# A change to a kernel

A Trainium2 kernel in raw Bass. Each change is traced through the code before it is run; then its result is given, and at the end why.

## The inputs

From the reference program:

~~~python
D_MODEL = 1024
BATCH = 1
SEQ = 256
DEPTH = 2
CHUNK = 64
Q_BLOCK = 128
MEM_LEN = 256
GMLP_BLOCK = 128
A_GROUPS = 4
A_CH = 128
A_WIDTH = A_GROUPS * A_CH
B_HEADS = 4
B_HEAD_DIM = 128
B_WIDTH = B_HEADS * B_HEAD_DIM
C_HEADS = 4
C_QK_DIM = 64
C_V_DIM = 2 * C_QK_DIM
C_WIDTH = C_HEADS * C_V_DIM
D_GROUPS = 8
D_WIDTH = 512
CONV_W = 3
EVEN_IN = 2 * A_WIDTH + 3 * B_WIDTH + B_HEADS
ODD_IN = 2 * (2 * C_HEADS * C_QK_DIM) + C_WIDTH + 3 * D_WIDTH
EVEN_MIX = A_WIDTH + B_WIDTH
ODD_MIX = C_WIDTH + D_WIDTH
M_HEADS = 4
M_HEAD_DIM = D_MODEL // M_HEADS
D_FF = 2816
N_EXPERTS = 8
TOP_K = 2
D_FF_EXPERT = 3584
REL_BUCKETS = 32
REL_MAX_DIST = 128
EPS = 1e-6
N_EVEN = (DEPTH + 1) // 2
N_ODD = DEPTH // 2
HEAD_DIM = 128
RET_HEADS = D_MODEL // (2 * HEAD_DIM)
RET_DK = HEAD_DIM
RET_DV = HEAD_DIM
HGRN_HEADS = D_MODEL // (2 * HEAD_DIM)
HGRN_DK = HEAD_DIM
HGRN_DV = HEAD_DIM
RET_WIDTH = RET_HEADS * RET_DV
HGRN_WIDTH = HGRN_HEADS * HGRN_DV
RET_QK_W = RET_HEADS * RET_DK
def setup_inputs(seed=0):
    out = dict(first_inputs(seed))
    for name, value in second_inputs(seed + 1).items():
        if name != "x":
            out[name + "_2"] = value
    return out
def setup_inputs(seed=0):
    import zlib
    import numpy as np
    out = dict(_drawn_inputs(seed))
    spreads = {}
    factors = {'norm_mem_q': 3.057,
     'norm_mem_kv': 3.335,
     'diff_lambda_q1': 5.048,
     'ret_norm_w_2': 8.0,
     'hgrn_norm_w_2': 8.0,
     'hgrn_lb_logits_2': 8.0,
     'norm1_w_2': 5.809,
     'norm2_w_2': 6.62,
     'ada_b_2': 3.301,
     'conv_b_2': 34.26,
     'final_norm_w_2': 7.366}
    for name, (base, spread) in spreads.items():
        noise = np.random.default_rng([zlib.crc32(name.encode()), seed]).standard_normal(out[name].shape)
        drawn = base * np.exp(spread * noise) if base else spread * noise
        out[name] = __import__('jax').numpy.asarray(drawn.astype(out[name].dtype))
    for name, factor in factors.items():
        out[name] = (out[name] * factor).astype(out[name].dtype)
    return out
~~~

## The kernel

This version passes the check below. Parts that the changes do not touch are left out, as marked.

~~~python
from contextlib import ExitStack
import math
import numpy as np
import concourse.bass as bass
from concourse import mybir
ACT = mybir.ActivationFunctionType
ALU = mybir.AluOpType
F32 = mybir.dt.float32
F32R = mybir.dt.float32r
I32 = mybir.dt.int32
AX = mybir.AxisListType
P = 128
D = 1024
KB = D // P
# ... lines 15 to 21 left out
NE = 8
FE = 3584
FBE = FE // P
CAP = 128
# ... lines 26 to 53 left out
NSWAP = 2048
# ... lines 55 to 87 left out
    before = len(units)
# ... lines 89 to 107 left out
def shape_constants():
# ... lines 109 to 126 left out
    late = np.zeros((P, NSWAP), np.float32)
# ... lines 128 to 130 left out
    put(late, LATE, "rot", rot)
    inv = (np.float32(10000.0) ** (-np.arange(0, P, 2, dtype=np.float32) / np.float32(P))).astype(np.float32)
    ang = (np.arange(S, dtype=np.float32)[None, :] * np.concatenate([inv, inv])[:, None]).astype(np.float32)
    put(late, LATE, "cos", np.cos(ang))
    put(late, LATE, "sin", np.sin(ang))
    gam = 1 - 2.0 ** (-5 - np.arange(H))
    gap = np.arange(S)[None, None, :] - i[:, None, None]
    put(late, LATE, "decay", np.where(gap >= 0, gam[None, :, None] ** np.maximum(gap, 0), 0))
    put(late, LATE, "restart", np.broadcast_to(np.arange(S) % CHUNK != 0, (P, S)))
# ... lines 140 to 145 left out
    return c, early, late, np.concatenate(masks, 1).astype(np.float32), onehot
# ... lines 147 to 158 left out
    def bank(self, key, i=0):
# ... lines 160 to 174 left out
def build(nc, w, out):
    ctx = ExitStack()
    with ctx:
        def sb(name, shape, dt=F32):
            return ctx.enter_context(nc.sbuf_tensor(name, shape, dt))
        def sem(name):
            return ctx.enter_context(nc.semaphore(name))
        def sb_both(name, shape):
            with nc.sbuf_tensor(name, shape, F32) as plain:
                pass
            return plain, sb(name + "_r", shape, F32R)
        const = sb("const", [P, NCONST])
        cols = sb("cols", [P, NCOLS])
        swap, swap_r = sb_both("swap", [P, NSWAP])
        lmask = sb("lmask", [P, 8 * P])
        ring, ring_r = zip(*(sb_both(f"ring{i}", [P, 4096]) for i in range(MSLOT)))
        xT = sb("xT", [P, KB, S])
        xn, xn_r = sb_both("xn", [P, KB, S])
        XH = sb("XH", [P, KB, S], F32R)
        mhat, mhat_r = sb_both("mhat", [P, KB, S])
        c_act = sb("c_act", [P, D])
        Z, Z_r = sb_both("Z", [P, 11 * 1024])
# ... lines 197 to 203 stand in the diff
        cnt_i = sb("cnt_i", [P, 1], I32)
        line = sb("line", [H, SPAN])
        bank = [ctx.enter_context(nc.psum_tensor(f"bank{i}", [P, 512], F32)) for i in range(8)]
        line_dram = nc.dram_tensor("rel_line", (H, SPAN), F32, kind="Internal")
        def cst(name):
            o, n = CONST[name]
            return const[:, o:o + n]
        def col(name, i, n=1):
            o = COLS[name][0] + i
            return cols[:, o:o + n]
        def swp(where, name):
            o, n = where[name]
            return swap[:, o:o + n]
        ident, ones, eps = cst("ident"), cst("ones"), cst("eps")
# ... lines 218 to 236 left out
        lg, selr, comb, pos = (tny(16).rearrange("p (t e) -> p t e", t=2) for _ in range(4))
# ... lines 238 to 254 left out
        cols_in = sem("cols_in")
        first_in = [sem(f"first_in{i}") for i in range(2)]
        early_in = sem("early_in")
        x_in = [sem(f"x_in{i}") for i in range(2)]
        lmask_in = sem("lmask_in")
        c_in = sem("c_in")
        wf_in = sem("wf_in")
        mem_in = sem("mem_in")
        swap_in = sem("swap_in")
        hot_in = sem("hot_in")
        line_out = sem("line_out")
        tile_in = sem("tile_in")
        out_done = sem("out_done")
        PER = dict(sq=8, sqa=1, rc=1, hrc=1, xn=8, xh=8, xl=0, mh=8, ml=8, fa=1, fb=1, fc=1, wf=1, wfh=1, vsq=1, vss=1, vrm=1, vn=1, ya=4, ws0=1,
# ... lines 269 to 275 stand in the diff
            inst -= sum(i < inst for i in ABSENT.get(name, ()))
            eng.wait_ge(sems[name], PER[name] * inst + k)
        SPLIT = {k: i for i, k in enumerate(("f", "f.out", "m0.q", "m0.out", "ffn0", "o", "o.out", "m1.q", "m1.out", "b0",
                                             "b0.out", "ffn1", "b1", "b1.out", "ffn2"))}
        low_base, n = {}, 0
        for key in SPLIT:
            low_base[key] = n
            n += {"f.out": 4, "m0.out": 0, "m1.out": 0}.get(key, KB)
        chain = {"dc": 0, "ac": 0}
        def link(eng, ins, name):
            chain[name] += 1
            ins.then_inc(sems[name], 1)
            eng.wait_ge(sems[name], chain[name])
        def moe_sems(tag):
            return {k: sem(f"moe{tag}_{k}") for k in
                    ("sel", "selc", "gat", "gev", "glo", "tr", "tev", "hi", "lo", "used", "silu", "h", "ht", "hev", "hlo",
                     "yev", "ylo", "sc", "scd")}
        M1, M2 = moe_sems(1), moe_sems(2)
# ... lines 294 to 311 left out
        for nm, j in units:
# ... lines 313 to 316 left out
            for q in range(2 if last_down else 4):
# ... lines 318 to 324 left out
                elif nm.endswith(".gu") or nm.endswith(".d") or nm in TOKEN_MAJOR:
                    wu_count += 1
                    release.append(("wu", wu_count))
# ... lines 328 to 360 left out
        for k, n in (("rl", 1), ("nrm6", 1), ("hm", 4), ("rp", 1)):
# ... lines 362 to 364 left out
        LAST_BANK = (4, 5, 6, 7)
# ... lines 366 to 377 left out
            for n in range(2):
                G.at[f"b{l}.hg", 2 + n] = G.at[f"b{l}.hg{2 + n}", 0]
            for n in range(4):
                G.at[f"b{l}.res", 4 + n] = G.at[f"b{l}.res4", n]
            plan_ffn(l + 1, 9 + 2 * l)
        G.plan("nrm12", 1)
        G.plan("spread12", 1)
        xnb = lambda kb: xn[:, kb, :]
        xnf = xn[:, :, :].rearrange("p b s -> p (b s)")
        mhf = mhat[:, :, :].rearrange("p b s -> p (b s)")
        h_raw = Z[:, FB * S:2 * FB * S].rearrange("p (f s) -> p f s", f=FB)
        h_hi = Z_r[:, 0:FB * S].rearrange("p (f s) -> p f s", f=FB)
        h_lo = Z_r[:, FB * S:2 * FB * S].rearrange("p (f s) -> p f s", f=FB)
        mn_hi = Z_r[:, 0:2048].rearrange("p (kb s) -> p kb s", kb=KB)
# ... lines 392 to 402 stand in the diff
        w_hi = [mhf_r[:, 0:1024], mhf_r[:, 1024:2048], Z_r[:, 9 * 1024:10 * 1024], Z_r[:, 10 * 1024:11 * 1024]]
        def P4(ap):
            return ap.rearrange("p (h t k) -> p h t k", h=H, t=2)
        SM = {0: ("f.S", P4(zs(5, 2))), 1: ("m0.S", P4(zs(8, 2))), 2: ("o.SA", P4(zs(4, 2))), 3: ("o.SB", P4(zs(8, 2))),
              4: ("m1.S", P4(zs(8, 2)))}
        PV = {0: ("f", P4(zs(7, 2)), SM[0][1]), 1: ("m0", P4(zs(0, 2)), SM[1][1]),
              2: ("o", P4(zs(0, 2)), SM[3][1]), 3: ("m1", P4(zs(0, 2)), SM[4][1])}
        BM = P4(zs(6, 2))
        tileR = zs(10).rearrange("p (h k) -> p h k", h=H)
        def quarter(u, q, ring=ring):
            return ring[moe_slot[u % MSLOT]][:, 1024 * q:1024 * (q + 1)]
        def wh(Q):
            return ring_r[NSLOT][:, 1024 * (Q % 4):1024 * (Q % 4 + 1)]
        def raw(Q, ring=ring):
# ... lines 417 to 423 left out
        def wait_quarter_used(eng, Q):
            key, n = release[Q]
            if key == "wu":
                eng.wait_ge(sems["wu"], n)
# ... lines 428 to 444 left out
        def wait_src(eng, i, kb):
# ... lines 446 to 454 left out
            elif i == 8:
                eng.wait_ge(M1["scd"], 4 * NE + kb // 2 + 2)
        @block.sync
        def _(sp):
            sp.dma_start(xT[:, 0:4, :], w["xT"][:, 0:4, :]).then_inc(x_in[0], 16)
            sp.dma_start(xT[:, 4:8, :], w["xT"][:, 4:8, :]).then_inc(x_in[1], 16)
            sp.dma_start(const[:, 0:NFIRST], w["const"][:, 0:NFIRST]).then_inc(const_in, 16)
            for k in range(2):
                a = slice(1024 * k, 1024 * (k + 1))
                sp.dma_start(ring[slot_of(0)][:, a], w["stream"][0, :, a]).then_inc(first_in[k], 16)
            sp.dma_start(cols[:, :], w["cols"]).then_inc(cols_in, 16)
            sp.dma_start(ring[slot_of(0)][:, 2048:4096], w["stream"][0, :, 2048:4096]).then_inc(w_full[slot_of(0)], 16)
            sp.sem_inc(w_full[slot_of(0)], 16)
            sp.dma_start(const[:, NFIRST:], w["const"][:, NFIRST:]).then_inc(const_late_in, 16)
            def load(i):
                nm, j = units[i]
                if NSLOT <= i < U_MOE or i >= U_MOE + NSLOT:
                    wait_slot_used(sp, i - NSLOT)
                elif i >= U_MOE:
                    sp.wait_ge(M1["used"], 4 * ((NE - 1) * NU + 2 * MSLOT + i - U_MOE + 1))
                half = 1024 if nm.endswith(".d") and j == FB // 4 else 2048
                for k in range(2):
                    a = slice(half * k, half * (k + 1))
                    sp.dma_start(ring[slot_of(i)][:, a], w["stream"][i, :, a]).then_inc(w_full[slot_of(i)], 16)
            def expert_unit(e, j, full):
                s = moe_slot[j % MSLOT]
                for k in range(2):
                    a = slice(2048 * k, 2048 * (k + 1))
                    sp.dma_start(ring[s][:, a], w["experts"][bass.ds(e, 1), j, :, a].rearrange(
                        "o p c -> (o p) c")).then_inc(full[s], 16)
            def rest_of_expert(it, e, m, full):
                for j in range(MSLOT, 21):
                    sp.wait_ge(m["used"], (it * NU + j - MSLOT + 1) * 4)
                    sp.sem_inc(slot_cleared, 1)
                    expert_unit(e, j, full)
            def experts(it0, m, full, first):
# ... lines 491 to 493 left out
                with sp.Fori(0, NE - 1) as e:
                    rest_of_expert(e + it0, e, m, full)
                    for j in range(MSLOT):
                        sp.wait_ge(m["used"], ((e + it0) * NU + NU - MSLOT + j + 1) * 4)
                        sp.sem_inc(slot_cleared, 1)
                        expert_unit(e + 1, j, full)
                rest_of_expert(it0 + NE - 1, NE - 1, m, full)
            sp.dma_start(zs(7), w["w_f"].rearrange("p kb c -> p (kb c)")).then_inc(wf_in, 16)
            load(1)
            sp.dma_start(zs(10)[0:32, 0:SPAN], w["onehot"]).then_inc(hot_in, 16)
            sp.dma_start(mhat[:, :, :], w["memT"]).then_inc(mem_in, 16)
            sp.dma_start(swap[:, :], w["early"]).then_inc(early_in, 16)
            for i in range(2, NSLOT):
                load(i)
            sp.dma_start(lmask[:, :], w["lmask"]).then_inc(lmask_in, 16)
            sp.dma_start(c_act[:, :], w["c"]).then_inc(c_in, 16)
            for i in range(NSLOT, U_MOE):
                load(i)
# ... lines 512 to 518 stand in the diff
                for r in range(PASSES - 1):
# ... lines 520 to 525 stand in the diff
                W(sp, "xn", 12, kb + 1)
                sp.dma_start(out[:, kb, :], xn[:, kb, :]).then_inc(out_done, 16)
            sp.wait_ge(out_done, 16 * KB)
        @block.gpsimd
        def _(pool):
            pool.memset(sg[:, 0, :], 0.0).then_inc(sems["sgz"], 1)
            W(pool, "sgz", 0)
            pool.wait_ge(early_in, 16)
            pool.memset(swp(EARLY, "w_s").rearrange("p (g i) -> p g i", g=H)[CHUNK:P, :, 0:CHUNK], 0.0)\
                .then_inc(sems["ws0"], 1)
        @block.tensor
        def _(pe):
            def products(dst, a_hi, a_lo, b_hi, b_lo, first, last):
                pe.matmul(dst, a_hi, b_hi, start=first, stop=False)
                pe.matmul(dst, a_hi, b_lo, start=False, stop=False)
                return pe.matmul(dst, a_lo, b_hi, start=False, stop=last)
            def weights(nm, j, q):
                Q = first_quarter[nm, j] + q
                pe.wait_ge(sems["wlo"], Q + 1)
                return wh(Q), raw(Q, ring_r)
            def used(mm, nm, j, q):
                key, n = release[first_quarter[nm, j] + q]
                if key == "wu":
                    mm.then_inc(sems["wu"], 1)
            def block_products(dst, hi, lo, x_hi, x_lo, have_hi, have_lo, order=range(KB)):
                for n, kb in enumerate(order):
                    a = slice(kb * P, (kb + 1) * P)
                    have_hi(kb)
                    pe.matmul(dst, hi[:, a], x_hi(kb), start=(n == 0), stop=False)
                    pe.matmul(dst, lo[:, a], x_hi(kb), start=False, stop=False)
                for n, kb in enumerate(order):
                    have_lo(kb)
                    mm = pe.matmul(dst, hi[:, kb * P:(kb + 1) * P], x_lo(kb), start=False, stop=(n == KB - 1))
                return mm
            def two_blocks(dsts, ws, x_hi, x_lo, have_hi, have_lo, one_bank=False):
                for kb in range(KB):
                    a = slice(kb * P, (kb + 1) * P)
# ... lines 563 to 580 left out
            def proj_f(nm, j, key, x_hi=xh, x_lo=xl, have=(ready, ready), order=range(KB), between=None, paired=False):
                if paired:
# ... lines 583 to 585 left out
                    done = two_blocks([bank[G.bank(key, 4 * j + m)][:, 0:S] for m in range(2)], ws, x_hi, x_lo, *have)
                    for m in range(2):
                        G.filled(done[m], key, 4 * j + m)
                for m in range(2 if paired else 0, 4):
# ... lines 590 to 594 left out
                    have_hi, have_lo = have if m == 0 else (ready, ready)
                    G.filled(block_products(bank[G.bank(key, i)][:, 0:S], hi, lo, x_hi, x_lo, have_hi, have_lo, order),
                             key, i)
            def proj_in_two(nm, key, have, order, between):
                have_hi, have_lo = have
                for half in range(2):
                    for m in range(4):
# ... lines 602 to 605 left out
                        dst = bank[G.bank(key, m)][:, 0:S]
                        for kb in order[4 * half:4 * half + 4]:
                            a = slice(kb * P, (kb + 1) * P)
                            if m == 0:
                                have_hi(kb)
                            pe.matmul(dst, hi[:, a], xh(kb), start=(kb == order[0]), stop=False)
                            pe.matmul(dst, lo[:, a], xh(kb), start=False, stop=False)
                        for kb in order[4 * half:4 * half + 4]:
                            if m == 0:
                                have_lo(kb)
                            mm = pe.matmul(dst, hi[:, kb * P:(kb + 1) * P], xl(kb), start=False, stop=(kb == order[-1]))
                        if half:
                            G.filled(mm, key, m)
            def proj_t(nm, j, x_hi=xh, x_lo=xl, between=None):
                for q in range(4):
# ... lines 621 to 623 left out
                    for k in range(2):
                        kb = 2 * q + k
                        c = slice(k * 512, (k + 1) * 512)
                        for t in range(NT):
                            a = slice(t * P, (t + 1) * P)
                            if kb == 0:
                                G.wait_free(pe, nm, 2 * j + t)
                            dst = bank[G.bank(nm, 2 * j + t)][:, :]
                            mm = products(dst, x_hi(kb)[:, a], x_lo(kb)[:, a], hi[:, c], lo[:, c], kb == 0, kb == KB - 1)
# ... lines 633 to 703 left out
            def ffn(i, ni, inst):
# ... lines 705 to 725 left out
                def out_products(d, f, hi, lo):
                    dst = bank[G.bank(key, d // 2)][:, (d % 2) * S:(d % 2 + 1) * S]
                    a = slice(d * P, (d + 1) * P)
                    pe.matmul(dst, hi[:, a], h_hi[:, f, :], start=(f == 0 and d % 2 == 0), stop=False,
                              skip_group_check=True)
                    pe.matmul(dst, lo[:, a], h_hi[:, f, :], start=False, stop=False, skip_group_check=True)
                    return pe.matmul(dst, hi[:, a], h_lo[:, f, :], start=False, stop=(f == FB - 1 and d % 2 == 1),
# ... lines 733 to 750 left out
            proj_f("f.q", 0, "f.q", have=split_ready("f"), paired=True)
            G.wait_free(pe, "f.f")
            W(pe, "wf", 0)
            dst = bank[G.bank("f.f")][:, 0:S]
            for kb in range(KB):
                mm = products(dst, wf_hi[:, kb * P:(kb + 1) * P], wf_lo[:, kb * P:(kb + 1) * P], xh(kb), xl(kb), kb == 0, kb == KB - 1)
# ... lines 757 to 798 left out
            have = (lambda kb: W(pe, "xh", n, kb + 1),
                    lambda kb: W(pe, "xl", 0, low_base["f.out"] + kb + 1) if kb < 4
                    else G.wait_drained(pe, "f.pv", kb - 4))
            for j in range(2):
                proj_f("f.out", j, "f.res", have=have if j == 0 else (ready, ready))
            def mem_attention(l, ni, smi, pvi):
# ... lines 805 to 810 left out
                for j in range(2):
                    proj_f(f"m{l}.q", j, f"m{l}.q", have=split_ready(f"m{l}.q") if j == 0 else (ready, ready))
# ... lines 813 to 841 left out
                have = (lambda kb: W(pe, "xh", SPLIT[f"m{l}.out"], kb + 1),
                        lambda kb: G.wait_drained(pe, f"m{l}.pv", kb // 2))
                for j in range(2):
                    proj_f(f"m{l}.out", j, f"m{l}.res", have=have if j == 0 else (ready, ready))
# ... lines 846 to 848 left out
            proj_f("o.q", 0, "o.q", have=split_ready("o"), paired=True)
# ... lines 850 to 889 left out
            def router_transposes(i):
                g, t = divmod(i, 2)
                G.wait_free(pe, "hm", i)
                for k in range(4):
                    mm = pe.transpose(bank[G.bank("hm", i)][:, k * P:(k + 1) * P],
                                      xg[:, 4 * g + k, t * P:(t + 1) * P], ident)
                G.filled(mm, "hm", i)
# ... lines 897 to 899 left out
            norm_sums(6)
            G.filled(router_rows(KB - 1), "rl")
            for i in range(3):
                router_transposes(i)
            G.wait_drained(pe, "nrm6")
            keep_busy("nrm6", 1)
            W(pe, "r1", 0)
            G.wait_free(pe, "rp")
            rp = bank[G.bank("rp")]
            pe.matmul(rp[:, 0:NE], cst("before"), selr[:, 0, :], start=True, stop=True)
            pe.matmul(rp[:, NE:2 * NE], cst("before"), selr[:, 1, :], start=True, stop=False)
            pe.matmul(rp[:, NE:2 * NE], ones, selr[:, 0, :], start=False, stop=True)
            pe.matmul(rp[:, 2 * NE:3 * NE], ones, selr[:, 0, :], start=True, stop=False)
            G.filled(pe.matmul(rp[:, 2 * NE:3 * NE], ones, selr[:, 1, :], start=False, stop=True), "rp")
# ... lines 914 to 920 stand in the diff
                        have(kb)
                    for t in range(2):
                        mm = pe.matmul(bank[4 + kb // 4][:, (kb % 4) * CAP:(kb % 4 + 1) * CAP],
                                       hm[:, t, kb * P:(kb + 1) * P], sel_t[:, t, :], start=(t == 0), stop=(t == 1))
                    if kb % 4 == 3:
                        mm.then_inc(m["gat"], 1)
            def hidden_transposes(it, j, m):
                pe.wait_ge(m["h"], it * NGU + j + 1)
                if j >= 2:
                    pe.wait_ge(m["hlo"], it * NGU + j - 1)
                for k in range(2):
                    mm = pe.transpose(bank[4 + j % 2][:, k * CAP:(k + 1) * CAP], sg[0:CAP, j % 2, k * P:(k + 1) * P],
                                      ident[0:CAP, 0:CAP])
                mm.then_inc(m["ht"], 1)
            def scatter(it, m, groups):
# ... lines 936 to 938 left out
                for g in groups:
                    pe.wait_ge(m["scd"], it * 4 + 1 + max(g - 1, 0))
                    for k in range(2):
                        d = 2 * g + k
                        dst = bank[6 + g % 2][:, k * S:(k + 1) * S]
                        pe.matmul(dst, y_hi[:, d * P:(d + 1) * P], selT, start=True, stop=False)
                        mm = pe.matmul(dst, y_lo[:, d * P:(d + 1) * P], selT, start=False, stop=True)
                    mm.then_inc(m["sc"], 1)
            def moe(it, m, ahead):
                pe.wait_ge(m["glo"], it * 2 + 2)
                for j in range(NGU):
                    for q in range(4):
                        pe.wait_ge(m["lo"], (it * NU + j) * 4 + q + 1)
                        lo, hi = quarter(j, q, ring_r), w_hi[q]
                        for k in range(2):
                            kb = 2 * q + k
                            a = slice(kb * CAP, (kb + 1) * CAP)
                            c = slice(k * 512, (k + 1) * 512)
# ... lines 957 to 963 left out
                    if j == 4:
                        pe.wait_ge(m["scd"], it * 4 + 4)
                        pe.wait_ge(m["selc"], it + 1)
                        for t in range(2):
                            pe.transpose(bank[6][0:CAP, t * P:(t + 1) * P], sel_t[:, t, :], ident)
                        for t in range(2):
                            mm = pe.matmul(bank[6][0:CAP, S:S + 1], sel_t[:, t, :], share[:, t:t + 1], start=(t == 0), stop=(t == 1))
                        mm.then_inc(m["tr"], 1)
                for j in range(7):
                    pe.wait_ge(m["hlo"], it * NGU + 2 * j + 2)
                    for q in range(4):
                        fb = 4 * j + q
                        a = slice(fb * CAP, (fb + 1) * CAP)
                        pe.wait_ge(m["lo"], (it * NU + NGU + j) * 4 + q + 1)
                        lo, hi = quarter(NGU + j, q, ring_r), w_hi[q]
                        for h in range(2):
                            c = slice(h * 512, (h + 1) * 512)
                            mm = products(bank[2 + h][0:CAP, :], HE_hi[:, a], HE_lo[:, a], hi[:, c], lo[:, c],
                                          fb == 0, fb == FBE - 1)
                        mm.then_inc(m["used"], 1)
                    if j == 0:
                        hidden_transposes(it, NGU - 1, m)
                    if j == 3 and ahead:
                        pe.wait_ge(m["hlo"], it * NGU + NGU)
                        gather(it + 1, m)
            def have_tokens(kb):
                if kb % 4 == 0:
# ... lines 991 to 997 stand in the diff
            moe(NE - 1, M1, False)
            with pe.If(most > CAP):
                n = NE * (PASSES - 1)
                with pe.Fori(0, PASSES - 1) as r:
                    with pe.Fori(0, NE) as e:
                        gather(r * NE + e, M2)
                        moe(r * NE + e, M2, False)
                pe.wait_ge(M2["tev"], n + 1)
                pe.wait_ge(M2["yev"], 2 * n + 2)
                pe.wait_ge(M2["ylo"], 2 * n + 2)
                pe.wait_ge(M2["scd"], 4 * n + 1)
            pe.wait_ge(M1["tev"], NE + 1)
            pe.wait_ge(M1["scd"], 4 * NE + 1)
            pe.wait_ge(M1["yev"], 2 * NE + 2)
            for g in range(4):
                if g % 2 == 0:
                    pe.wait_ge(M1["ylo"], 2 * NE + 1 + g // 2)
                for k in range(2):
                    d = 2 * g + k
                    dst = bank[LAST_BANK[g]][:, k * S:(k + 1) * S]
                    pe.matmul(dst, y_hi[:, d * P:(d + 1) * P], selT, start=True, stop=False)
                    mm = pe.matmul(dst, y_lo[:, d * P:(d + 1) * P], selT, start=False, stop=True)
                mm.then_inc(M1["sc"], 1)
# ... lines 1021 to 1042 left out
            pe.wait_ge(swap_in, 16)
            for l in range(2):
# ... lines 1045 to 1047 left out
                proj_f(f"b{l}.hf", 0, f"b{l}.hf", have=split_ready(f"b{l}"), paired=True)
# ... lines 1049 to 1067 left out
                def level(lv):
                    key = f"b{l}.lv{lv}"
                    if lv == 0:
                        W(pe, "kq", l)
# ... lines 1072 to 1134 left out
        def _(act):
            at = [0]
            def prep(n=1):
                for Q in range(at[0], at[0] + n):
# ... lines 1139 to 1143 left out
                    if Q_MOE <= Q < Q_MOE + 4:
                        act.wait_ge(M1["used"], 4 * NU * NE)
                    elif Q >= 4:
                        wait_quarter_used(act, Q - 4)
                    act.activation(wh(Q), raw(Q), ACT.Copy).then_inc(sems["whi"], 1)
# ... lines 1149 to 1158 left out
            def sqrt_table():
                link(act, act.activation(early_root, eps, ACT.Sqrt), "ac")
# ... lines 1161 to 1164 left out
            def split_x(i, base=None, kbs=range(KB)):
                for kb in kbs:
                    W(act, "xn", i, kb + 1)
                    if base is None:
                        ins = act.activation(XH[:, kb, :], xnb(kb), ACT.Copy)
# ... lines 1170 to 1172 left out
            def split_rows(src, b0, ready):
                for b in range(4):
                    ready(b)
                    act.activation(XH[:, b0 + b, :], fm(src)[:, b, :], ACT.Copy).then_inc(sems["xh"], 1)
            def mem_high(l):
                for kb in range(KB):
                    act.activation(mn_hi[:, kb, :], mhat[:, kb, :], ACT.Copy, scale=col("norm_mem_kv", 8 * l + kb))\
                        .then_inc(sems["mh"], 1)
            def evac(key, i, dst, func=ACT.Copy, scale=1.0, width=S, off=0):
                G.wait_full(act, key, i)
                G.drained(act.activation(dst, bank[G.bank(key, i)][:, off:off + width], func, scale=scale), key, i)
# ... lines 1184 to 1206 left out
            link(act, act.activation(early_root, xT[:, 0, 0:1], ACT.Sqrt, scale=0.0, bias=1.0), "ac")
# ... lines 1208 to 1215 left out
            act.activation(wf_hi, zs(7), ACT.Copy).then_inc(sems["wfh"], 1)
# ... lines 1217 to 1222 left out
            link(act, act.activation(f2, f1, ACT.Abs), "ac")
            link(act, act.activation(f2, f2, ACT.Exp, scale=-1.0), "ac")
# ... lines 1225 to 1247 left out
            for h in range(H):
                G.wait_full(act, "f.pv", h)
                act.activation(XH[:, 4 + h, :], bank[G.bank("f.pv", h)][:, 0:S], ACT.Copy).then_inc(sems["xh"], 1)
            prep(4)
            mem_high(0)
            W(act, "lb1", 0)
            act.activation(lbc[:, 0:8], lbc[:, 0:8], ACT.Exp).then_inc(sems["lb2"], 1)
# ... lines 1255 to 1257 left out
            def mem_attention(l, ni, smi, pvi):
# ... lines 1259 to 1279 left out
                for h in range(H):
                    G.wait_full(act, f"m{l}.pv", h)
                    act.activation(XH[:, 2 * h:2 * h + 2, :].rearrange("p a b -> p (a b)"),
                                   bank[G.bank(f"m{l}.pv", h)][:, :], ACT.Copy).then_inc(sems["xh"], 2)
                prep(4)
            def ffn(i, ni, base=None):
# ... lines 1286 to 1296 left out
                def hidden_high(fb):
                    G.wait_drained(act, f"ffn{i}.gu{fb // 2}", fb % 2)
                    act.activation(h_hi[:, fb, :], h_raw[:, fb, :], ACT.Copy).then_inc(sems["hh"], 1)
# ... lines 1300 to 1338 left out
            act.dma_start(tileR, bass.AP(line_dram, 0, [[1, P], [SPAN, H], [1, S]])).then_inc(tile_in, 16)
# ... lines 1340 to 1369 left out
            def high(it, u, m, full, base, reuse=True, quarters=range(4)):
                s = moe_slot[u % MSLOT]
                act.wait_ge(full[s], it * 96 + 32 * (base[s] + u // MSLOT + 1))
                for q in quarters:
                    if reuse:
                        act.wait_ge(m["used"], (it * NU + u - 1) * 4 + q + 1)
                    act.activation(w_hi[q], quarter(u, q), ACT.Copy).then_inc(m["hi"], 1)
            norm(6)
            W(act, "rc", 6)
            high(0, 0, M1, w_full, before_moe, False, range(0, 2))
            for i in range(4):
                evac("hm", i, hm[:, i % 2, (i // 2) * 512:(i // 2 + 1) * 512], scale=rcol[:, 0, i % 2:i % 2 + 1], width=512)
            W(act, "r2", 0, 1)
            act.activation(comb.rearrange("p t e -> p (t e)"), comb.rearrange("p t e -> p (t e)"), ACT.Exp)\
                .then_inc(sems["rt"], 1)
            high(0, 0, M1, w_full, before_moe, False, range(2, 3))
            def gathered(it, m, halves=range(2)):
                for b in halves:
                    act.wait_ge(m["gat"], it * 2 + b + 1)
                    act.activation(GT_hi[:, 4 * b * CAP:4 * (b + 1) * CAP], bank[4 + b][:, 0:4 * CAP],
                                   ACT.Copy).then_inc(m["gev"], 1)
            def moe(it, m, full, base, ahead):
                def turned(j):
                    act.wait_ge(m["ht"], it * NGU + j + 1)
                    act.activation(HE_hi[:, 2 * j * CAP:2 * (j + 1) * CAP],
                                   bank[4 + j % 2][:, 0:2 * CAP], ACT.Copy).then_inc(m["hev"], 1)
                for u in range(NU):
# ... lines 1397 to 1401 left out
                        act.wait_ge(m["used"], (it * NU + u + 1) * 4)
                        act.activation(sg[0:CAP, u % 2, :], bank[u % 2][0:CAP, 0:S], ACT.Silu).then_inc(m["silu"], 1)
                    if u == 5:
                        act.wait_ge(m["tr"], it + 1)
                        act.activation(slot_share, bank[6][0:CAP, S:S + 1], ACT.Copy)
                        act.activation(selT, bank[6][0:CAP, 0:S], ACT.Copy).then_inc(m["tev"], 1)
                    if 0 < u <= NGU:
                        turned(u - 1)
                    if u == NGU + 3 and ahead:
                        gathered(it + 1, m)
                act.wait_ge(m["used"], (it * NU + NU) * 4)
                for b in range(2):
                    act.activation(y_hi[:, b * 512:(b + 1) * 512], bank[2 + b][0:CAP, :], ACT.Copy, scale=slot_share)\
                        .then_inc(m["yev"], 1)
# ... lines 1416 to 1421 stand in the diff
                moe(e, M1, w_full, before_moe, True)
            moe(NE - 1, M1, w_full, before_moe, False)
            with act.If(most > CAP):
                with act.Fori(0, PASSES - 1) as r:
                    with act.Fori(0, NE) as e:
                        gathered(r * NE + e, M2)
                        high(r * NE + e, 0, M2, w_full2, [0] * MSLOT, False)
                        moe(r * NE + e, M2, w_full2, [0] * MSLOT, False)
                act.wait_ge(M2["ylo"], 2 * NE * (PASSES - 1) + 2)
            for l in range(2):
                if l == 0:
                    sqrt_table()
                    squares(8)
                    prep(2)
                    G.wait_full(act, "nrm8")
                    G.drained(act.activation(sums8[:, :], bank[G.bank("nrm8")][0:2, 0:S], ACT.Copy), "nrm8")
                    W(act, "mp", 0)
                    act.activation(quad, quad, ACT.Sqrt).then_inc(sems["mq"], 1)
# ... lines 1440 to 1451 left out
                link(act, act.activation(T9, z, ACT.Abs), "ac")
                link(act, act.activation(T9, T9, ACT.Exp, scale=-1.0), "ac")
# ... lines 1454 to 1498 left out
        def _(dve):
            def dlink(ins):
                link(dve, ins, "dc")
# ... lines 1502 to 1519 left out
            def low(n=1, rows=True):
                for Q in range(at[0], at[0] + n):
                    nm, j, q = quarters[Q]
                    dve.wait_ge(sems["whi"], Q + 1)
                    dve.tensor_tensor(raw(Q, ring_r), raw(Q), wh(Q).bitcast(F32), ALU.subtract).then_inc(sems["wlo"], 1)
# ... lines 1525 to 1538 left out
            def norm_apply(i, src=xT, dst=xn, hold=False):
# ... lines 1540 to 1542 left out
                for kb in range(KB):
                    dve.scalar_tensor_tensor(out=dst[:, kb, :], in0=src[:, kb, :], scalar=g(kb),
# ... lines 1545 to 1549 left out
            def norm(i, src=xT, dst=xn):
                norm_column(i)
                norm_apply(i, src, dst)
            def x_low(inst, base=None):
                for kb in range(KB):
                    W(dve, "xh", SPLIT[inst], kb + 1)
                    hi = XH[:, kb, :].bitcast(F32)
                    if base is None:
                        ins = dve.tensor_tensor(xn_r[:, kb, :], xn[:, kb, :], hi, ALU.subtract)
                    else:
                        ins = dve.scalar_tensor_tensor(out=xn_r[:, kb, :], in0=xn[:, kb, :],
                                                       scalar=modc[:, base + kb:base + kb + 1], in1=hi,
                                                       op0=ALU.add, op1=ALU.subtract)
                    ins.then_inc(sems["xl"], 1)
            def rows_low(inst, src, b0, done=0):
                for b in range(4):
                    W(dve, "xh", SPLIT[inst], done + b + 1)
                    dve.tensor_tensor(xn_r[:, b0 + b, :], fm(src)[:, b, :], XH[:, b0 + b, :].bitcast(F32), ALU.subtract)\
                        .then_inc(sems["xl"], 1)
            def mem_low(l):
                for kb in range(KB):
                    W(dve, "mh", l, kb + 1)
                    dve.scalar_tensor_tensor(out=mn_lo[:, kb, :], in0=mhat[:, kb, :],
                                             scalar=col("norm_mem_kv", 8 * l + kb), in1=mn_hi[:, kb, :].bitcast(F32),
                                             op0=ALU.mult, op1=ALU.subtract).then_inc(sems["ml"], 1)
            def evac(key, i, dst, width=S):
                G.wait_full(dve, key, i)
                G.drained(dve.tensor_copy(dst, bank[G.bank(key, i)][:, 0:width]), key, i)
# ... lines 1578 to 1621 left out
            dve.tensor_tensor(wf_lo, zs(7), wf_hi.bitcast(F32), ALU.subtract).then_inc(sems["wf"], 1)
# ... lines 1623 to 1629 left out
            dlink(dve.scalar_tensor_tensor(out=f3, in0=f1, scalar=0.0, in1=f2, op0=ALU.min, op1=ALU.subtract))
# ... lines 1631 to 1674 left out
            for h in range(H):
                W(dve, "xh", SPLIT["f.out"], 5 + h)
                G.drained(dve.tensor_tensor(xn_r[:, 4 + h, :], bank[G.bank("f.pv", h)][:, 0:S],
                                            XH[:, 4 + h, :].bitcast(F32), ALU.subtract), "f.pv", h)
# ... lines 1679 to 1684 left out
            dve.tensor_tensor(lbc[:, 0:4], l0, lbc[:, 8:12], ALU.subtract)
            dve.tensor_tensor(lbc[:, 4:8], l1, lbc[:, 8:12], ALU.subtract).then_inc(sems["lb1"], 1)
# ... lines 1687 to 1693 left out
            W(dve, "lb2", 0)
# ... lines 1695 to 1698 left out
            dlink(dve.tensor_tensor(lbc[:, 8:12], lbc[:, 0:4], lbc[:, 0:4], ALU.subtract))
            dlink(dve.tensor_tensor(lbc[:, 16:20], lbc[:, 0:4], lbc[:, 4:8], ALU.add))
            dlink(dve.tensor_tensor(lbc[:, 12:16], lbc[:, 16:20], lbc[:, 0:4], ALU.subtract))
            dlink(dve.tensor_scalar(lbc[:, 16:24], lbc[:, 8:16], -1.0, 1.0, ALU.mult, ALU.add))
            W(dve, "lam2", 0)
            dlink(dve.tensor_tensor(lam[:, 4:5], lam[:, 3:4], lam[:, 2:3], ALU.subtract))
# ... lines 1705 to 1709 left out
            def mem_attention(l, ni, smi, pvi):
# ... lines 1711 to 1728 left out
                for h in range(H):
                    W(dve, "xh", SPLIT[f"m{l}.out"], 2 * h + 2)
                    G.drained(dve.tensor_tensor(xn_r[:, 2 * h:2 * h + 2, :].rearrange("p a b -> p (a b)"),
                                                bank[G.bank(f"m{l}.pv", h)][:, :],
                                                XH[:, 2 * h:2 * h + 2, :].rearrange("p a b -> p (a b)").bitcast(F32),
                                                ALU.subtract), f"m{l}.pv", h)
# ... lines 1735 to 1746 left out
            def ffn(i, ni, inst, base=None, gate=None):
# ... lines 1748 to 1760 left out
                def hidden_low(fb):
                    W(dve, "hh", i, fb + 1)
                    dve.tensor_tensor(h_lo[:, fb, :], h_raw[:, fb, :], h_hi[:, fb, :].bitcast(F32), ALU.subtract)\
# ... lines 1764 to 1859 left out
            def head_scaled(i, pvkey, Y, gain, gate=None, pair=2):
                for h in range(H):
                    a = slice(h * S, (h + 1) * S)
# ... lines 1863 to 1874 left out
            def head_normed(i, Y):
                for h in range(H):
                    a = slice(h * S, (h + 1) * S)
# ... lines 1878 to 1918 left out
            dlink(dve.tensor_reduce(selr, gt, AX.X, ALU.add))
            dlink(dve.tensor_reduce(top, lg, AX.X, ALU.max))
            dlink(dve.tensor_tensor(comb, lg, top.unsqueeze(2).to_broadcast([P, NT, NE]), ALU.subtract))
            dve.memset(tiny[:, 255:256], 0.0).then_inc(sems["r2"], 1)
            sel2, comb2 = selr.rearrange("p t e -> p (t e)"), comb.rearrange("p t e -> p (t e)")
            dve.tensor_scalar(sel2, sel2, 2.0, None, ALU.is_lt).then_inc(sems["r1"], 1)
            W(dve, "r1", 0)
            def shares():
                W(dve, "rt", 0)
                dlink(dve.tensor_tensor(comb2, comb2, sel2, ALU.mult))
                dlink(dve.tensor_reduce(den, comb, AX.X, ALU.add))
                dlink(dve.reciprocal(den, den))
                for t in range(2):
                    dlink(dve.tensor_scalar(comb[:, t, :], comb[:, t, :], den[:, t:t + 1], None, ALU.mult))
            G.wait_full(dve, "rp")
            rp = bank[G.bank("rp")]
            dlink(dve.tensor_copy(pos.rearrange("p t e -> p (t e)"), rp[:, 0:2 * NE]))
            dlink(dve.tensor_reduce(cntf[:, 0:1], rp[:, 2 * NE:3 * NE], AX.X, ALU.max))
            G.drained(dve.tensor_copy(cnt_i[:, :], cntf[:, 0:1]), "rp")
# ... lines 1938 to 1944 stand in the diff
                    a = slice(4 * b * CAP, 4 * (b + 1) * CAP)
                    dve.wait_ge(m["gev"], it * 2 + b + 1)
                    dve.tensor_tensor(GT_lo[:, a], bank[4 + b][:, 0:4 * CAP], GT_hi[:, a].bitcast(F32), ALU.subtract)\
                        .then_inc(m["glo"], 1)
            def expert_low(it, u, m, quarters=range(4)):
                for q in quarters:
                    dve.wait_ge(m["hi"], (it * NU + u) * 4 + q + 1)
                    dve.tensor_tensor(quarter(u, q, ring_r), quarter(u, q),
                                      w_hi[q].bitcast(F32), ALU.subtract).then_inc(m["lo"], 1)
            def add_scattered(it, m, groups, banks=(6, 7, 6, 7)):
                for g in groups:
                    dve.wait_ge(m["sc"], it * 4 + g + 1)
                    dve.tensor_tensor(xT[:, 2 * g:2 * g + 2, :],
                                      bank[banks[g]][:, :].rearrange("p (a s) -> p a s", a=2),
                                      xT[:, 2 * g:2 * g + 2, :], ALU.add).then_inc(m["scd"], 1)
            def moe(it, e, m, ahead):
                dve.tensor_copy(share.unsqueeze(2), comb[:, :, bass.ds(e, 1)]).then_inc(m["selc"], 1)
                for u in range(NU):
# ... lines 1963 to 1970 left out
                    if 0 < u <= NGU:
                        a = slice(2 * (u - 1) * CAP, 2 * u * CAP)
                        dve.wait_ge(m["hev"], it * NGU + u)
                        dve.tensor_tensor(HE_lo[:, a], bank[4 + (u - 1) % 2][:, 0:2 * CAP],
                                          HE_hi[:, a].bitcast(F32), ALU.subtract).then_inc(m["hlo"], 1)
# ... lines 1976 to 1983 left out
                for b in range(2):
                    a = slice(b * 512, (b + 1) * 512)
                    dve.wait_ge(m["yev"], it * 2 + b + 3)
                    dve.scalar_tensor_tensor(out=y_lo[:, a], in0=bank[2 + b][0:CAP, :], scalar=slot_share,
                                             in1=y_hi[:, a].bitcast(F32), op0=ALU.mult, op1=ALU.subtract)\
                        .then_inc(m["ylo"], 1)
            dve.memset(tiny[:, 255:256], 0.0).then_inc(M1["scd"], 1)
            select(0, 0, None, M1)
            expert_low(0, 0, M1, range(0, 2))
            low_tokens(0, M1, range(0, 1))
            expert_low(0, 0, M1, range(2, 3))
            low_tokens(0, M1, range(1, 2))
            expert_low(0, 0, M1, range(3, 4))
            shares()
            G.wait_drained(dve, "rp")
            most = dve.value_load(cnt_i[0:1, 0:1])
# ... lines 2000 to 2005 stand in the diff
            with dve.If(most > CAP):
                dve.wait_ge(M1["tev"], NE + 1)
                dve.wait_ge(M1["yev"], 2 * NE + 2)
                dve.wait_ge(M1["ylo"], 2 * NE + 2)
                dve.sem_inc(M2["scd"], 1)
                dve.sem_inc(M2["tev"], 1)
                dve.sem_inc(M2["yev"], 2)
                dve.sem_inc(M2["ylo"], 2)
                with dve.Fori(0, PASSES - 1) as r:
                    with dve.Fori(0, NE) as e:
                        select(r * NE + e, e, r + 1, M2)
                        low_tokens(r * NE + e, M2)
                        expert_low(r * NE + e, 0, M2)
                        moe(r * NE + e, e, M2, False)
            add_scattered(NE, M1, range(4), LAST_BANK)
# ... lines 2021 to 2028 left out
            dve.tensor_scalar(m8, m8, 1.0 / D, EPS, ALU.mult, ALU.add).then_inc(sems["mp"], 1)
            W(dve, "mq", 0)
# ... lines 2031 to 2038 left out
            dve.wait_ge(swap_in, 16)
            dve.wait_ge(lmask_in, 16)
            for l in range(2):
# ... lines 2042 to 2059 left out
                for h in range(H):
                    a = slice(h * S, (h + 1) * S)
# ... lines 2062 to 2067 left out
                for h in range(H):
                    a = slice(h * S, (h + 1) * S)
                    ins = dve.tensor_scalar(kk[:, a], kk[:, a], lbc[:, 16 + 4 * l + h:17 + 4 * l + h], None, ALU.mult)
                    dlink(ins)
                dve.memset(tiny[:, 255:256], 0.0).then_inc(sems["kq"], 1)
# ... lines 2073 to 2077 left out
                dlink(dve.scalar_tensor_tensor(out=T9, in0=z, scalar=0.0, in1=T9, op0=ALU.min, op1=ALU.subtract))
                dlink(dve.tensor_tensor(E, E, T10, ALU.add))
                dlink(dve.tensor_tensor(T9, T9, E, ALU.add))
                for h in range(H):
                    a = slice(h * S, (h + 1) * S)
# ... lines 2083 to 2091 left out
                def level_exponents(lv):
                    if lv == 8:
# ... lines 2094 to 2098 left out
                        dve.tensor_tensor(cs(e4, 1), end(1), cs(b4, 1), ALU.subtract)
                        dlink(dve.tensor_tensor(cs(e4, 0), end(0), cs(b4, 0), ALU.subtract))
# ... lines 2101 to 2105 left out
                    if m < CHUNK:
                        dve.tensor_tensor(e1, b1, ref, ALU.subtract)
                    else:
                        dve.tensor_copy(e1, b1)
                    dve.tensor_tensor(e0, ref, b0, ALU.subtract).then_inc(sems["dd"], 1)
# ... lines 2111 to 2258 left out
def kernel(**inputs):
    import concourse.bacc as bacc
    from concourse.bass_utils import run_bass_kernel_spmd as run
    const, early, late, lmask, onehot = shape_constants()
# ... lines 2263 to 2268 left out
    arrays = {"const": const, "early": early, "late": late, "lmask": lmask, "onehot": onehot,
# ... lines 2270 to 2284 left out
~~~

## The check

Each version is built for the chip and then run in the instruction-level simulator with its race detector on. The run must end, and the outputs must be finite and agree with the reference within bounds. A version can fail by a data race, a semaphore race, a deadlock, NaN or inf, wrong values, a read of memory that it has not written, or a refusal by the build. The simulator fills memory that was never written with NaN and refuses most reads of bytes that still belong to an earlier tile.

## Change 1, to the kernel above

~~~diff
--- before.py
+++ after.py
@@ -197,7 +197,7 @@
         flog = sb("flog", [H, S])
         sg = sb("sg", [P, 2, S])
         sums8 = sb("sums8", [2, S])
-        route = sb("route", [P, 2, CAP])
+        route, route_r = sb_both("route", [P, 2, CAP])
         routeT = sb("routeT", [CAP, S], F32R)
         modc = sb("modc", [P, 96])
         tiny = sb("tiny", [P, 256])
@@ -269,7 +269,7 @@
                    smax=4, sexp=4, p=4, pc=4, hsq=4, y=4, rgs=1, lam1=1, lam2=1, act0=1,
                    sg=FB, cv0=FB, cv1=FB, cv2=FB, adar=NADA, hh=FB, hl=FB, sgz=1,
                    yd=4, z0=1, z1=1, z2=1, kk=1, rot=2, dd=8, ee=8, xx=8,
-                   wu=0, whi=0, wlo=0, mp=1, mq=1, lb1=1, lb2=1, r1=1, r2=1, rt=1, kq=1, dc=0, ac=0)
+                   wu=0, whi=0, wlo=0, mp=1, mq=1, lb1=1, lb2=1, r1=1, r2=1, rt=1, thi=2, tlo=2, kq=1, dc=0, ac=0)
         sems = {k: sem("s_" + k) for k in PER}
         ABSENT = {"sq": (7,), "sqa": (7, 8), "rc": (7,), "xn": (7,)}
         def W(eng, name, inst, k=1):
@@ -392,11 +392,13 @@
         mn_lo = swap_r[:, :].rearrange("p (kb s) -> p kb s", kb=KB)
         wf_hi, wf_lo = Z_r[:, 0:1024], Z_r[:, 1024:2048]
         hm = zs(0, 2).rearrange("p (t d) -> p t d", t=2)
+        hm_hi = swap_r[:, :].rearrange("p (t d) -> p t d", t=2)
+        hm_lo = Z_r[:, 0:2048].rearrange("p (t d) -> p t d", t=2)
         xg = fm(zs(4, 2), KB)
         at = 2048
         HE_hi, HE_lo = (Z_r[:, at + i * FBE * CAP:at + (i + 1) * FBE * CAP] for i in range(2))
         at += 2 * FBE * CAP
-        sel_t, selT = route[:, :, :], routeT[:, :]
+        sel_t, sel_r, selT = route[:, :, :], route_r[:, :, :], routeT[:, :]
         y_hi, y_lo = (XH[0:CAP, 4 * i:4 * i + 4, :].rearrange("p b s -> p (b s)") for i in range(2))
         xnf_r, mhf_r = (a[:, :, :].rearrange("p b s -> p (b s)") for a in (xn_r, mhat_r))
         GT_hi, GT_lo = (xnf_r[:, i * KB * CAP:(i + 1) * KB * CAP] for i in range(2))
@@ -512,7 +514,6 @@
             experts(0, M1, w_full, lambda j: wait_slot_used(sp, U_MOE - NSLOT + j) if j < NSLOT
                     else wait_quarter_used(sp, Q_MOE - 1))
             G.wait_drained(sp, "rp")
-            sp.dma_start(swap[:, :], w["late"]).then_inc(swap_in, 16)
             most = sp.value_load(cnt_i[0:1, 0:1])
             with sp.If(most > CAP):
                 sp.wait_ge(M1["used"], 4 * NU * NE)
@@ -520,6 +521,8 @@
                     experts(NE * r, M2, w_full2,
                             lambda j: sp.wait_ge(M2["used"], 4 * (NU * NE * r - MSLOT + j + 1)) if r else None)
                 sp.wait_ge(M2["used"], 4 * NU * NE * (PASSES - 1))
+            sp.wait_ge(M1["gat"], 2 * NE)
+            sp.dma_start(swap[:, :], w["late"]).then_inc(swap_in, 16)
             for i in range(U_MOE, len(units)):
                 load(i)
             for kb in range(KB):
@@ -914,7 +917,18 @@
             router_transposes(3)
             keep_busy("nrm6", 1)
             G.wait_drained(pe, "rp")
-            def gather(it, m, have=None):
+            def gather(it, m):
+                pe.wait_ge(m["sel"], it * 2 + 2)
+                W(pe, "tlo", 0, 2)
+                for kb in range(KB):
+                    a = slice(kb * P, (kb + 1) * P)
+                    dst = bank[4 + kb // 4][:, (kb % 4) * CAP:(kb % 4 + 1) * CAP]
+                    for t in range(2):
+                        pe.matmul(dst, hm_hi[:, t, a], sel_r[:, t, :], start=(t == 0), stop=False)
+                        mm = pe.matmul(dst, hm_lo[:, t, a], sel_r[:, t, :], start=False, stop=(t == 1))
+                    if kb % 4 == 3:
+                        mm.then_inc(m["gat"], 1)
+            def first_gather(it, m, have=None):
                 pe.wait_ge(m["sel"], it * 2 + 2)
                 for kb in range(KB):
                     if have:
@@ -991,7 +1005,7 @@
                     for i in (0, 1) if kb == 0 else (2, 3):
                         G.wait_drained(pe, "hm", i)
             assert not {G.bank("hm", 2), G.bank("hm", 3)} & {4, 5}
-            gather(0, M1, have_tokens)
+            first_gather(0, M1, have_tokens)
             most = pe.value_load(cnt_i[0:1, 0:1])
             with pe.Fori(0, NE - 1) as e:
                 moe(e, M1, True)
@@ -1416,6 +1430,8 @@
             gathered(0, M1, range(0, 1))
             high(0, 0, M1, w_full, before_moe, False, range(3, 4))
             gathered(0, M1, range(1, 2))
+            for t in range(2):
+                act.activation(hm_hi[:, t, :], hm[:, t, :], ACT.Copy).then_inc(sems["thi"], 1)
             G.wait_drained(act, "rp")
             most = act.value_load(cnt_i[0:1, 0:1])
             with act.Fori(0, NE - 1) as e:
@@ -1938,7 +1954,7 @@
             def select(it, e, r, m):
                 slots = cst("iota")[:, 0:CAP] if r is None else cst("iota")[:, bass.ds(r * CAP, CAP)]
                 for t in range(2):
-                    dve.tensor_scalar(sel_t[:, t, :], slots, pos[:, t, bass.ds(e, 1)], selr[:, t, bass.ds(e, 1)],
+                    dve.tensor_scalar(sel_r[:, t, :], slots, pos[:, t, bass.ds(e, 1)], selr[:, t, bass.ds(e, 1)],
                                       ALU.is_equal, ALU.mult).then_inc(m["sel"], 1)
             def low_tokens(it, m, halves=range(2)):
                 for b in halves:
@@ -2000,6 +2016,10 @@
             dve.tensor_scalar(selT, const[0:CAP, 0:S], 0.0, None, ALU.mult).then_inc(M1["tev"], 1)
             dve.tensor_scalar(y_hi, const[0:CAP, 0:D], 0.0, None, ALU.mult).then_inc(M1["yev"], 2)
             dve.tensor_scalar(y_lo, const[0:CAP, 0:D], 0.0, None, ALU.mult).then_inc(M1["ylo"], 2)
+            for t in range(2):
+                W(dve, "thi", 0, t + 1)
+                dve.tensor_tensor(hm_lo[:, t, :], hm[:, t, :], hm_hi[:, t, :].bitcast(F32), ALU.subtract)\
+                    .then_inc(sems["tlo"], 1)
             with dve.Fori(0, NE - 1) as e:
                 moe(e, e, M1, True)
             moe(NE - 1, NE - 1, M1, False)
~~~

### Trace

1. Hunks in order.
   - `route` becomes an `sb_both` pair, `route`/`route_r`.
   - `PER` gains `thi=2, tlo=2`, so two semaphores are added.
   - `hm_hi` is a view of `swap_r`, `hm_lo` a view of `Z_r[:, 0:2048]`, and `sel_r` a view of `route_r`.
   - On sync, the `late` load into `swap` moves from just after `G.wait_drained(sp, "rp")` to after the overflow `If`, behind `sp.wait_ge(M1["gat"], 2 * NE)`.
   - On PE, `gather` becomes a two-term F32R product; the old body becomes `first_gather`, used once.
   - ACT writes `hm_hi` in two pieces.
   - DVE's `select` writes `sel_r`, and DVE writes `hm_lo` in two pieces before its expert loop.

2. Allocation. `sb_both` opens the plain tensor, closes it, then allocates the F32R one of equal shape, as for `swap` and `Z`. `route` stays at 2·128·4 = 1024 bytes a partition, so there is no growth. `sel_t` and `sel_r` name the same bytes. `select` writes 0/1 as `is_equal` times `selr`, and 0 and 1 survive the F32R format exactly. `first_gather`, the transposes into `bank[6]` and the share matmul still read them as F32 through `sel_t`. No reader sees an altered value.

3. Shapes. `swap_r` has NSWAP = 2048 columns, giving t=2, d=1024. `hm_lo` has the same shape. `HE_hi` begins at 2048, and two blocks of 28·128 = 3584 end at 9216, where `w_hi[2]` starts at 9·1024 = 9216. Columns 0:2048 are clear of both. The definition of `zs` is left out, but `zs(7)` is 1024 wide in its uses and `hm = zs(0, 2)` splits into t=2; reading it as columns 0:2048 makes `hm_lo` lie exactly over `hm`.

4. Does writing `hm_lo` over `hm` destroy tokens still wanted? Readers of `hm` are `first_gather` on PE, the two ACT copies, and DVE's subtract. ACT's copies follow `gathered(0, M1, range(1, 2))`, which waits `gat >= 0*2+1+1 = 2`. That second increment is attached to PE's kb=7 matmul, after every `hm` read in `first_gather`; matmuls complete in program order per the Trainium skill's TensorE page. DVE waits `thi >= 1` for t=0 and `thi >= 2` for t=1, hence after ACT has read that half and PE has read both. In the subtract, `in0` and `out` coincide element for element; `tensor_tensor` has no two-port mode under the VectorE page, so no shifted second stream arises. Later gathers use only `hm_hi` and `hm_lo`. The overwrite is ordered.

5. Does ACT read its own `hm` evacuations too early? The `evac("hm", i, ...)` writes are by ACT itself, and issue order alone would not suffice. `have_tokens` makes PE wait drained for `hm` 0,1 at kb=0 and 2,3 at kb=4; only then comes `gat` = 2, which ACT waits on. The chain passes through completion semaphores.

6. Is `swap` free when ACT writes `hm_hi`? Earlier contents are the early constants and `mn_lo` of the memory attentions. The old overwrite by DMA waited only for `rp` drained. ACT now waits for `gat` = 2, which needs `sel >= 2`, which DVE issues after the `rp` drain on its in-order queue. PE's `mn_lo` reads for both memory attentions precede its `first_gather`. ACT therefore starts later than the old overwrite could. Some early-constant readers are in omitted lines; this chain covers earlier PE and DVE work.

7. Can the moved DMA overwrite `hm_hi` too soon? `gat` counts on M1: `first_gather` gives 2; the Fori bodies it=0..6 call `gather(it+1)`, 2 each, giving 14; total 16 = 2·NE. The last increments come from `gather(7)` inside `moe(6)`, and `moe(NE-1, M1, False)` gathers nothing. The value 16 thus means all M1 reads of `hm_hi` are over. DVE's read of `hm_hi` is also over, since each `gather` waits `tlo >= 2`.

8. The overflow passes also read `hm_hi` on PE. Sync's `If` ends with `sp.wait_ge(M2["used"], 4 * NU * NE * (PASSES - 1))`, reached only after the final M2 expert, behind its gather on the same PE queue. The DMA follows that. Both branches are closed.

9. Is `late` read before it arrives? PE waits `swap_in` 16 before its b-layer loop, and DVE does too. The target and the single increment of 16 are unchanged. ACT's b-layer lines are partly omitted; no printed ACT line reads `swap` there.

10. Could the added waits form a cycle? DVE issues `select(0)`, the `expert_low` parts, `low_tokens` and `shares` before `W(dve, "thi", 0, t+1)`. ACT, before `thi`, needs `gat` 1 and 2, supplied by PE from `sel` and the `hm` drains. DVE's `expert_low(0,0,M1,range(3,4))` needs hi = 4, issued by ACT ahead of its second `gathered`. None needs `tlo`. PE first waits `tlo` in `moe(0)` at j=3 of the down part; DVE gives it before entering the Fori. Sync needs `gat` = 16 after all expert units are requested; `gather(7)` needs `hlo` and weights of expert 6, already requested by then. The loads from U_MOE follow and are needed only after the experts. There is no cycle.

11. Semaphore values. `W` computes PER·0 + k, giving thresholds 1, 2 and 2. `thi` is raised only by ACT and `tlo` only by DVE, twice each, neither inside a loop, so M2's repeated waits remain true. The printed `PER` names reach 62, plus 38 for the two MoE sets and the named ones; two more are a small growth.

12. PSUM in `gather`. Per kb the order is hi t=0 (start), lo t=0, hi t=1, lo t=1 (stop). A start clears bits for the whole bank, as the PSUM page states, but each 128-column group finishes before the next begins, so earlier groups only keep data. Banks 4 and 5 are reused behind the unchanged `hlo >= it*NGU + NGU` wait. The sum hi·sel + lo·sel restores the token to nearly F32 accuracy; no product is missing because sel is exact.

13. Operand legality. Both matmul operands are F32R. Producers write through F32R views: ACT Copy into `hm_hi`, DVE subtract into `hm_lo`, `tensor_scalar` into `sel_r`; the last form already produces `y_hi` and `selT`. Moving width is 128 columns, within one bank. Partition starts are all 0.

14. Rewriting `sel_r` for the next expert: the waits around that `select` are in omitted lines. The new gather reads the bytes at the old gather's place in PE order, ahead of that expert's `tr`, so the reader's completion marks keep their positions.

15. Weighing. No fault was found. The riskiest access is DVE's in-place `hm_lo` write over `hm`, closed by `act.wait_ge(m["gat"], it * 2 + b + 1)` ahead of the `thi` increments; next is the moved `late` load, closed by `sp.wait_ge(M1["gat"], 2 * NE)`. The forecast is a pass, with residual doubt over omitted users of `swap`.

Verdict before the run: it passes the check (chance of passing: 85 in 100).

### Result

The version read memory that it had not written, or went out of bounds.

~~~text
RuntimeError: Attempt to read data for sbuf tensor route (id: 37) accessed memory that's potentially conflicting with
  - route_r (line 179, 
~~~

## Trying a fix

The message refuses a read through `route`, id 37, because its bytes conflict with `route_r`; line 179, where the printed text is cut, is the `return` inside `sb` that allocates `route_r`. The change makes `select` write only `sel_r`, a view of `route_r`, but leaves `sel_t` on `route`. `first_gather` waits for `sel` and then reads `sel_t`; the transposes into `bank[6]` and the share matmul read it too. Equal addresses do not help, since the bytes now belong to `route_r`. The repair must give these F32 reads the owner's tensor. A bitcast in the definition of `sel_t` mends every printed use at once. The other new views hold: `hm_hi` is read only through `swap_r`, and each half of `hm` is read before `hm_lo` replaces it.

~~~diff
--- before.py
+++ after.py
@@ -399,5 +399,5 @@
         HE_hi, HE_lo = (Z_r[:, at + i * FBE * CAP:at + (i + 1) * FBE * CAP] for i in range(2))
         at += 2 * FBE * CAP
-        sel_t, sel_r, selT = route[:, :, :], route_r[:, :, :], routeT[:, :]
+        sel_t, sel_r, selT = route_r[:, :, :].bitcast(F32), route_r[:, :, :], routeT[:, :]
         y_hi, y_lo = (XH[0:CAP, 4 * i:4 * i + 4, :].rearrange("p b s -> p (b s)") for i in range(2))
         xnf_r, mhf_r = (a[:, :, :].rearrange("p b s -> p (b s)") for a in (xn_r, mhat_r))
~~~

`select` and all printed readers now name `route_r`; the F32 readers use a bitcast, as the kernel already does for `XH`. The stored zeros and ones are unchanged, and no bytes, waits or counts are added. The remaining risk is a second fault behind this early one, chiefly an omitted user of `swap` or a refusal in the new F32R gather. The printed chains over `gat`, `thi` and `tlo` hold, so a pass is likely. Chance of passing: 86 in 100.

The patched version passed the check.

The run confirms that giving `sel_t` and `sel_r` one tensor satisfies the check, with the F32R `gather` and the moved `late` load kept. It tests no hunk alone, and the patched version was not run on a chip. The patch only quiets the check: the bytes, values, instructions and waits stay as they were, and nothing is given up. Allocating `route` once as F32R, as `routeT` is, would serve too.

## Why change 1 failed

The rule that decides the case comes from the message and the check's stated refusal: most reads through one tensor of bytes that another tensor holds are refused, even where the two tensors lie at the same addresses. Before the change `select` wrote and every printed reader read through `route` itself, so one tensor held the bytes.

For this pair only the checker objects: the bytes are the same, the values are 0 or 1, and `pe.wait_ge(m["sel"], it * 2 + 2)` orders the read behind the write. No run on a chip is shown.

The trace in hindsight. Step 2 went wrong. It stated that "`sel_t` and `sel_r` name the same bytes" and concluded "No reader sees an altered value". It assumed that equal bytes make the names interchangeable.

The printed `sb_both` shows the plain tensor's `with` block ending before the second allocation. Setting `sel_r[:, t, :]` in `select` beside `sel_t[:, t, :]` in `first_gather` would have shown a write under one name and a read under the other. The existing `.bitcast(F32)` reads of `XH`, `mn_hi` and `wf_hi` show the form that the patched version uses.

Step 13 repeated the gap: it checked F32R producers and matmul operands but not the plain readers of `route`. Step 11 added two semaphores to 62, but the 62 printed `PER` names already include `thi` and `tlo`; the conclusion stands.

Step 6 was also wrong to say that the old overwrite of `swap` "waited only for `rp` drained" and that ACT "starts later than the old overwrite could". On sync the old load stood behind `experts(0, M1, ...)`, whose last `rest_of_expert` waits for `M1["used"]` counts of expert 7. ACT writes `hm_hi` before expert 0, so the change overwrites `swap` much earlier than before. That write rests on the `gat` chain and on where the earlier readers of `swap` stand, some of them in omitted lines; the passing run reported no fault there.

To carry over. When a change gives a buffer a second tensor over the same bytes, list each read with the tensor name of its last writer; after a write through the new tensor, most reads through the closed one are refused, while a bitcast view of one tensor passed here.
